# A change to a kernel

A Trainium2 kernel in Tile. Each change is traced through the code before it is run; then its result is given, and at the end why.

## The inputs

From the reference program:

~~~python
D_MODEL = 2048
BATCH = 1
SEQ = 256
DEPTH = 1
N_MIXERS = 2
N_A_LAYERS = (DEPTH + N_MIXERS - 1) // N_MIXERS
N_B_LAYERS = DEPTH // N_MIXERS
HGRN_EXPAND = 128
HGRN_HEADS = D_MODEL // HGRN_EXPAND
HGRN_KEY_DIM = HGRN_HEADS * HGRN_EXPAND
HGRN_HEAD_V = D_MODEL // HGRN_HEADS
CHUNK = 64
CONV_WIDTH = 3
FFN_DIM = 5632
EPS = 1e-6
kernel_name = "bidir_hgrn2_shortconv_convffn_hybrid"
_drawn_inputs = setup_inputs
def setup_inputs(seed: int = 0) -> dict:
    key = jax.random.key(seed)
    ks = jax.random.split(key, 16)
    D, K, F = D_MODEL, HGRN_KEY_DIM, FFN_DIM
    nrm = lambda k, shape, scale: jax.random.normal(k, shape, jnp.float32) * scale
    return {
        "x": nrm(ks[0], (BATCH, SEQ, D), 1.0),
        "hgrn_w_in": nrm(ks[1], (N_A_LAYERS, D, 3 * K + 2 * D), D ** -0.5),
        "hgrn_w_out": nrm(ks[2], (N_A_LAYERS, D, D), D ** -0.5),
        "hgrn_gnorm": 1.0 + nrm(ks[3], (N_A_LAYERS, HGRN_HEAD_V), 0.02),
        "hgrn_lower_bounds": nrm(ks[4], (2, N_A_LAYERS, K), 1.0),
        "sconv_w_in": nrm(ks[5], (N_B_LAYERS, D, 3 * D), D ** -0.5),
        "sconv_w_conv": nrm(ks[6], (N_B_LAYERS, CONV_WIDTH, D), CONV_WIDTH ** -0.5),
        "sconv_w_out": nrm(ks[7], (N_B_LAYERS, D, D), D ** -0.5),
        "ffn_w_in": nrm(ks[8], (DEPTH, D, 2 * F), D ** -0.5),
        "ffn_w_conv": nrm(ks[9], (DEPTH, CONV_WIDTH, 2 * F), CONV_WIDTH ** -0.5),
        "ffn_w_out": nrm(ks[10], (DEPTH, F, D), F ** -0.5),
        "norm_pre_mix": 1.0 + nrm(ks[11], (DEPTH, D), 0.02),
        "norm_post_mix": 1.0 + nrm(ks[12], (DEPTH, D), 0.02),
        "norm_pre_ffn": 1.0 + nrm(ks[13], (DEPTH, D), 0.02),
        "norm_post_ffn": 1.0 + nrm(ks[14], (DEPTH, D), 0.02),
    }
def setup_inputs(seed=0):
    import zlib
    import numpy as np
    out = dict(_drawn_inputs(seed))
    spreads = {}
    factors = {'hgrn_gnorm': 3.392, 'norm_post_mix': 3.532, 'norm_pre_ffn': 3.352, 'norm_post_ffn': 4.829}
    for name, (base, spread) in spreads.items():
        noise = np.random.default_rng([zlib.crc32(name.encode()), seed]).standard_normal(out[name].shape)
        drawn = base * np.exp(spread * noise) if base else spread * noise
        out[name] = __import__('jax').numpy.asarray(drawn.astype(out[name].dtype))
    for name, factor in factors.items():
        out[name] = (out[name] * factor).astype(out[name].dtype)
    return out
~~~

## The kernel

This version passes the check below.

~~~python
from collections import deque
from contextlib import ExitStack
import numpy as np
import concourse.bass as bass
import concourse.tile as tile
from concourse import mybir
from concourse._compat import with_exitstack
from concourse.masks import make_identity
F32 = mybir.dt.float32
F32R = mybir.dt.float32r
U8 = mybir.dt.uint8
AF = mybir.ActivationFunctionType
ALU = mybir.AluOpType
AX = mybir.AxisListType
P = 128
T = 256
D = 2048
KT = D // P
NH = 16
HG = 4
NG = NH // HG
FF = 5632
FT = FF // P
NJ = FF // 512
EPS = 1e-6
NLEV = 7
LOOK = 3
WARM = 18
ORDER = [(s, g) for g in range(NG - 1) for s in "qfbgv"][:-1]
ORDER += [("q", NG - 1), ("f", NG - 1), ("b", NG - 1), ("v", NG - 2), ("g", NG - 1), ("v", NG - 1)]
C_PRE = 0
C_PREF = C_PRE + KT
C_GN = C_PREF + KT
C_LB = C_GN + 1
C_CW = C_LB + 2 * NH
C_END = C_CW + 3 * 2 * FT
@with_exitstack
def encoder_layer(
    ctx: ExitStack,
    tc: tile.TileContext,
    x: bass.AP,
    w_in: bass.AP,
    w_o: bass.AP,
    w_up: bass.AP,
    w_dn: bass.AP,
    par: bass.AP,
    post: bass.AP,
    masks: bass.AP,
    out: bass.AP,
):
    nc = tc.nc
    V, S, G = nc.vector, nc.scalar, nc.gpsimd
    def pool(stack, name, bufs=1, **kw):
        return stack.enter_context(tc.tile_pool(name=name, bufs=bufs, **kw))
    const = pool(ctx, "const")
    small = pool(ctx, "small")
    wraw = pool(ctx, "wraw", 3)
    wspl = pool(ctx, "wspl", 4)
    astack = ExitStack()
    acts = pool(astack, "acts", side="right")
    ps_g = pool(ctx, "ps_g", 6, space=bass.MemoryType.PSUM)
    ps_t = pool(ctx, "ps_t", 2, space=bass.MemoryType.PSUM)
    def stile(n, name):
        return small.tile([P, n], F32, name=name, tag=name)
    prm = const.tile([P, C_END], F32, name="prm")
    ident = const.tile([P, P], F32, name="ident")
    mneg = const.tile([P, 2 * HG], F32, name="mneg")
    r1 = const.tile([P, T], F32, name="rt", tag="rt")
    x_v = x.rearrange("(m p) d -> p m d", p=P)
    out_v = out.rearrange("(m p) d -> p m d", p=P)
    chunks = []
    chunks += [(w_in, 4 * "qfbvg".index(s) + g, 4) for s, g in ORDER]
    chunks += [(w_o, n, 4) for n in range(4)]
    C_UP = len(chunks)
    chunks += [(w_up, c, 4) for j in range(NJ) for c in (j, NJ + j)]
    chunks += [(w_dn, n, NJ) for n in range(4)]
    subs = [(ci, s) for ci, (_, _, nkg) in enumerate(chunks) for s in range(2 * nkg)]
    raws, parts = {}, {}
    at = {"prep": 0, "use": 0, "chunk": 0, "load": 0}
    soon, later, extra = deque(), deque(), []
    def step():
        if soon or later:
            (soon or later).popleft()()
    def load(pieces=1):
        ci, s = subs[at["load"]]
        wd, c, _ = chunks[ci]
        raw = wraw.tile([P, 4, 512], F32, name="raw", tag="raw")
        src = wd[c, s // 2].rearrange("p (k n) -> p k n", n=512)
        w = 4 // pieces
        raws[ci, s // 2] = raw
        at["load"] += 2
        for i in range(pieces):
            nc.sync.dma_start(raw[:, w * i : w * i + w], src[:, w * i : w * i + w])
            yield
    def prep(upto):
        while at["prep"] < min(upto, len(subs)):
            i = at["prep"]
            if at["load"] <= i:
                list(load())
            ci, s = subs[i]
            src = raws[ci, s // 2][:, 2 * (s % 2) : 2 * (s % 2) + 2, :]
            pl, sfx = (extra[0], str(s)) if ci == C_UP - 1 and s >= 2 * chunks[ci][2] - 4 else (wspl, "")
            hi = pl.tile([P, 2, 512], F32R, name="whi", tag="whi" + sfx)
            lo = pl.tile([P, 2, 512], F32R, name="wlo", tag="wlo" + sfx)
            for j in [slice(0, 1), slice(1, 2)] if i == 0 else [slice(0, 2)]:
                S.copy(hi[:, j], src[:, j])
                V.tensor_tensor(lo[:, j], src[:, j], hi[:, j].bitcast(F32), op=ALU.subtract)
            parts[ci, s] = (hi, lo)
            at["prep"] += 1
    nop = lambda: None
    def flush():
        while soon or later:
            step()
    def gemm(xx, order="plain", need=None, pre=None, mid=None):
        ci = at["chunk"]
        at["chunk"] += 1
        nsub = 2 * chunks[ci][2]
        base = subs.index((ci, 0))
        both = lambda r: [(s, m) for s in r for m in range(2)]
        each = lambda r: [(s, m) for m in range(2) for s in r]
        if order == "plain":
            seq = both(range(nsub))
        elif order == "head":
            seq = each(range(4)) + both(range(4, nsub))
        else:
            seq = both(range(nsub - 4)) + each(range(nsub - 4, nsub))
        ps = [ps_g.tile([P, 512], F32, name="pg", tag="pg") for _ in range(2)]
        for s, m in seq:
            if s == need:
                flush()
            if pre and m == 0:
                pre(s)
            if order == "head" and s < 4:
                ahead = 4 + m * s
            elif order == "tail" and s >= nsub - 4 - LOOK:
                late = s - (nsub - 4)
                ahead = nsub + (min(0, 2 * late) if late < 0 else late + 1 if m == 0 else 4)
            else:
                ahead = s + (LOOK if ci else 1)
            prep(base + ahead)
            hi, lo = parts[ci, s]
            for j in range(2):
                k = 2 * s + j
                a, b = (xx[:, k, i, m * P : (m + 1) * P] for i in range(2))
                mm = nc.tensor.matmul(ps[m], a, hi[:, j, :], start=(k == 0), stop=False)
                if j == 0 and (order == "head" and s < 4 or order == "tail" and m == 1 and s >= nsub - 4):
                    tc.keep_in_program_order(mm)
                nc.tensor.matmul(ps[m], a, lo[:, j, :], start=False, stop=False)
                nc.tensor.matmul(ps[m], b, hi[:, j, :], start=False, stop=(k == 2 * nsub - 1))
            if m == 1 or order == "head" and s < 4:
                step()
            if mid and (s, m) == (nsub - 1, 0):
                mid(ps)
        return ps
    def gemm_t(xx, need=None, pre=None):
        ci = at["chunk"]
        at["chunk"] += 1
        nsub = 2 * chunks[ci][2]
        base = subs.index((ci, 0))
        ps = [ps_g.tile([P, 2, T], F32, name="pg", tag="pg") for _ in range(4)]
        for s in range(nsub):
            if s == need:
                flush()
            if pre:
                pre(s)
            prep(base + s + (LOOK if ci else 1))
            hi, lo = parts[ci, s]
            for n in range(4):
                cs = slice(n * P, (n + 1) * P)
                for j in range(2):
                    k = 2 * s + j
                    nc.tensor.matmul(ps[n], hi[:, j, cs], xx[:, k], start=(k == 0), stop=False)
                    last = k == 2 * nsub - 1
                    nc.tensor.matmul(ps[n][:, 0, :], lo[:, j, cs], xx[:, k, 0, :], start=False, stop=last)
            step()
        return ps
    def rsqrt_mean(dst, ss, n):
        V.tensor_scalar(dst, ss, 1.0 / n, EPS, op0=ALU.mult, op1=ALU.add)
        G.tensor_tensor(dst, dst, mneg[:, : dst.shape[1]], op=ALU.pow)
    def spread(rs, name):
        tp = ps_t.tile([P, 2, T], F32, name="tp", tag="tp")
        for m in range(2):
            a = rs[:, m : m + 1].broadcast_to([P, P])
            nc.tensor.matmul(tp[:, 0, m * P : (m + 1) * P], a, ident, start=True, stop=True)
        S.copy(name, tp[:, 0, :])
    def two_tiles(dst_fn, srcs, after=None):
        def one(i):
            tp = ps_t.tile([P, 2, T], F32, name="tp", tag="tp")
            for j in range(2):
                for m in range(2):
                    c0 = (2 * i + j) * P
                    nc.tensor.transpose(tp[:, j, m * P : (m + 1) * P], srcs[m][:, c0 : c0 + P], ident)
            dst_fn(i, tp)
            if i == 1 and after:
                after()
        soon.extend([lambda: one(0), lambda: one(1)])
    xx = acts.tile([P, KT, 2, T], F32R, name="xx", tag="xx")
    hstack = ExitStack()
    sstack = ExitStack()
    spool = pool(sstack, "start", side="right")
    xs = spool.tile([P, 2, D], F32, name="xs")
    def load_x(a, b):
        nc.sync.dma_start(xs[:, :, a:b], x_v[:, :, a:b])
    nc.sync.dma_start(prm[:, :C_CW], par[:, :C_CW])
    load_x(0, 256)
    first = load(4)
    next(first), next(first)
    load_x(256, 512)
    list(first)
    load_x(512, 1024)
    list(load(2))
    load_x(1024, 1536)
    load_x(1536, 2048)
    make_identity(nc, ident)
    G.memset(mneg, -0.5)
    def load_rest():
        nc.sync.dma_start(prm[:, C_CW:], par[:, C_CW:])
    warm = ps_t.tile([P, 2, T], F32, name="tp", tag="tp")
    for i in range(WARM):
        nc.tensor.transpose(warm[:, 0, :P], ident, ident)
    lbr = prm[:, C_LB : C_LB + 2 * NH].rearrange("p (n l) -> p n l", l=1)
    lmx, lex, lsm = (spool.tile([P, 2 * NH], F32, name=n) for n in ("lmx", "lex", "lsm"))
    lb, lb1 = stile(2 * NH, "lb"), stile(2 * NH, "lb1")
    V.tensor_reduce(lmx, lbr, axis=AX.X, op=ALU.max)
    V.tensor_tensor(lex, lbr.rearrange("p n l -> p (n l)"), lmx, op=ALU.subtract)
    S.activation(lex, lex, AF.Exp)
    V.tensor_reduce(lsm, lex.rearrange("p (n l) -> p n l", l=1), axis=AX.X, op=ALU.add)
    V.reciprocal(lsm, lsm)
    V.tensor_tensor(lex, lex, lsm, op=ALU.mult)
    V.tensor_tensor(lb, lex, lex, op=ALU.subtract)
    V.tensor_scalar(lb1, lb, -1.0, 1.0, op0=ALU.mult, op1=ALU.add)
    def split_x(k2):
        tp = ps_t.tile([P, 2, T], F32, name="tp", tag="tp")
        for j in range(2):
            k = 2 * k2 + j
            for m in range(2):
                nc.tensor.transpose(tp[:, j, m * P : (m + 1) * P], xs[:, m, k * P : (k + 1) * P], ident)
        for j in range(2):
            k = 2 * k2 + j
            w1 = prm[:, C_PRE + k : C_PRE + k + 1]
            S.activation(xx[:, k, 0, :], tp[:, j, :], AF.Copy, scale=w1)
        for j in range(2):
            k = 2 * k2 + j
            w1 = prm[:, C_PRE + k : C_PRE + k + 1]
            V.scalar_tensor_tensor(
                xx[:, k, 1, :], tp[:, j, :], w1, xx[:, k, 0, :].bitcast(F32), op0=ALU.mult, op1=ALU.subtract
            )
    ss1, rs1 = stile(8, "ss1"), stile(2, "rs1")
    def square_x(q):
        for m in range(2):
            jk = spool.tile([P, 512], F32, name="jk", tag="jk", bufs=2)
            i = 4 * m + q
            c = slice(q * 512, (q + 1) * 512)
            tc.keep_in_program_order(S.activation(jk, xs[:, m, c], AF.Square, accum_out=ss1[:, i : i + 1]))
    def mean_x():
        sx = stile(2, "sx")
        V.tensor_reduce(sx, ss1.rearrange("p (m q) -> p m q", q=4), axis=AX.X, op=ALU.add)
        rsqrt_mean(rs1, sx, D)
        soon.extend([nop, lambda: spread(rs1, r1)])
    split_x(0)
    split_x(1)
    ps0 = gemm_t(xx, pre=lambda s: split_x(s + 2) if 2 * s + 4 < KT else None)
    soon.extend([lambda q=q: square_x(q) for q in range(4)] + [mean_x])
    ps1 = gemm_t(xx)
    load_rest()
    sstack.close()
    opool = pool(hstack, "oacts", side="right")
    oo = opool.tile([P, KT, 2, T], F32R, name="oo")
    mk = opool.tile([P, NLEV - 1, P], U8, name="mk")
    nc.sync.dma_start(mk, masks.rearrange("p (l t) -> p l t", t=P))
    rstack = ExitStack()
    hp = pool(rstack, "hgrn")
    nat = pool(rstack, "nat", 2)
    nsub_h = 2 * HG
    def silu_nat(ps, m, dst):
        sg = nat.tile([P, 512], F32, name="sg", tag="sg")
        S.activation(sg, ps[m], AF.Sigmoid, scale=rs1[:, m : m + 1])
        V.scalar_tensor_tensor(dst, ps[m], rs1[:, m : m + 1], sg, op0=ALU.mult, op1=ALU.mult)
    st = {}
    def each_token(ps, dst, r):
        for i, p in enumerate(ps):
            z = dst[:, i, :]
            S.copy(z, p[:, 1, :])
            V.tensor_tensor(z, p[:, 0, :], z, op=ALU.add)
        V.tensor_tensor(dst, dst, r[:, None, :].broadcast_to([P, len(ps), T]), op=ALU.mult)
    def do_q(g):
        ps = gemm_t(xx) if g else ps0
        qT = hp.tile([P, HG, T], F32, name="qT", tag="qT")
        each_token(ps, qT, r1)
        sg = nat.tile([P, HG, T], F32, name="qn", tag="qn")
        S.activation(sg, qT, AF.Sigmoid)
        V.tensor_tensor(qT, qT, sg, op=ALU.mult)
        st["q", g] = qT
    def do_f(g, d):
        ps = gemm_t(xx) if g or d else ps1
        sn = nat.tile([P, HG, T], F32, name="qn", tag="qn")
        each_token(ps, sn, r1)
        S.activation(sn, sn, AF.Sigmoid)
        if d == 0:
            flush()
            st["f", g] = hp.tile([P, 2, HG, T], F32, name="f", tag="f")
            st["k", g] = hp.tile([P, 2, HG, T], F32, name="ks", tag="ks")
            st["d", g] = hp.tile([P, 2, HG, T], F32, name="qs", tag="qs")
        f, kk, qq = st["f", g][:, d], st["k", g][:, d], st["d", g][:, 1 - d]
        def put():
            for h in range(HG):
                c = d * NH + g * HG + h
                V.tensor_scalar(
                    f[:, h, :], sn[:, h, :], lb1[:, c : c + 1], lb[:, c : c + 1], op0=ALU.mult, op1=ALU.add
                )
        def rest():
            V.tensor_scalar(kk, f, -1.0, 1.0, op0=ALU.mult, op1=ALU.add)
            V.tensor_tensor(qq, st["q", g], f, op=ALU.mult)
        soon.extend([put, rest])
    def cut(t, off, dims):
        return bass.AP(t.tensor, t.offset + off, [list(t.ap[0])] + dims)
    def halves(t, m, c0=0, n=HG * T):
        return cut(t, c0, [[2 * m, n // (2 * m)], [HG * T + m, 2], [1, m]])
    def do_scores(g):
        q, ks, qs = st["q", g], st["k", g], st["d", g]
        Sd = hp.tile([P, nsub_h, P], F32, name="Sd", tag="Sd", bufs=2)
        So = [hp.tile([P, HG, P], F32, name="So", tag=f"So{d}", bufs=2) for d in range(2)]
        st["S", g] = (Sd, So)
        bp = [st["f", g]]
        kc = [None]
        def diag(i):
            if i == 0:
                kc[0] = hp.tile([P, HG, T], F32, name="kc", tag="kc")
                V.tensor_tensor(kc[0], ks[:, 0], ks[:, 1], op=ALU.add)
            sc = ps_t.tile([P, HG, P], F32, name="sc", tag="tp")
            for j in range(HG):
                h, b = (HG * i + j) // 2, (HG * i + j) % 2
                sl = slice(b * P, (b + 1) * P)
                nc.tensor.matmul(sc[:, j, :], kc[0][:, h, sl], q[:, h, sl], start=True, stop=True)
            V.tensor_tensor(
                Sd[:, HG * i : HG * i + HG, :], sc, ident[:, None, :].broadcast_to([P, HG, P]), op=ALU.mult
            )
            if i == 1:
                gather(1)
        def gather(m):
            kc[0] = hp.tile([P, HG, T], F32, name="kc", tag="kc")
            S.copy(kc[0].rearrange("p h (n two m) -> p (h n) two m", two=2, m=m), halves(ks, m))
        def level(lev):
            m = 1 << lev
            scs = []
            for i in range(2):
                sc = ps_t.tile([P, HG, P], F32, name="sc", tag="tp")
                for j in range(HG):
                    h, b = (HG * i + j) // 2, (HG * i + j) % 2
                    sl = slice(b * P, (b + 1) * P)
                    r = halves(qs, m, h * T + b * P, P)
                    nc.tensor.matmul(sc[:, j, :], kc[0][:, h, sl], r, start=True, stop=True)
                scs.append(sc)
            w = HG * T // m
            act = lambda t: cut(t, 0, [[HG * T + m, 2], [2 * m, w // 2], [1, m]])
            V.tensor_tensor(act(ks), act(ks), cut(bp[0], 1, [[w - 1, 2], [2, w // 2], [0, m]]), op=ALU.mult)
            if lev < NLEV - 1:
                gather(2 * m)
            V.tensor_tensor(act(qs), act(qs), cut(bp[0], w + 1, [[-(w + 1), 2], [2, w // 2], [0, m]]), op=ALU.mult)
            if lev < NLEV - 1:
                nbp = hp.tile([P, 2, w // 2], F32, name="bp", tag=f"bp{lev}")
                bv = cut(bp[0], 0, [[2, w], [1, 2]])
                V.tensor_tensor(nbp.rearrange("p d n -> p (d n)"), bv[:, :, 0], bv[:, :, 1], op=ALU.mult)
                bp[0] = nbp
            for i, sc in enumerate(scs):
                sd = Sd[:, HG * i : HG * i + HG, :]
                if lev == NLEV - 1:
                    S.copy(sd[:m, :, m:], sc[:m, :, m:])
                    S.copy(sd[m:, :, :m], sc[m:, :, :m])
                else:
                    V.copy_predicated(sd, mk[:, lev, None, :].broadcast_to([P, HG, P]), sc)
        def across(d):
            sc = ps_t.tile([P, HG, P], F32, name="sc", tag="tp")
            s0, t0 = d * P, (1 - d) * P
            for h in range(HG):
                nc.tensor.matmul(
                    sc[:, h, :], ks[:, d, h, s0 : s0 + P], qs[:, 1 - d, h, t0 : t0 + P], start=True, stop=True
                )
            S.copy(So[d], sc)
        later.extend([lambda: diag(0), lambda: diag(1)])
        later.extend([lambda lev=lev: level(lev) for lev in range(NLEV)])
        later.extend([lambda: across(0), lambda: across(1)])
    def do_g(g):
        ps = gemm(xx)
        sg = [nat.tile([P, 512], F32, name="gg", tag=f"gg{m}", bufs=1) for m in range(2)]
        for m in range(2):
            silu_nat(ps, m, sg[m])
        st["g", g] = sg
    def do_v(g):
        ps = gemm(xx)
        v = hp.tile([P, 2, 512], F32, name="v", tag="v")
        for m in range(2):
            S.activation(v[:, m, :], ps[m], AF.Copy, scale=rs1[:, m : m + 1])
        st["v", g] = v
    def do_o(g):
        (Sd, So), v, sg = st["S", g], st["v", g], st["g", g]
        og = []
        def one(b):
            o = ps_t.tile([P, HG, P], F32, name="sc", tag="tp")
            for h in range(HG):
                cs = slice(h * P, (h + 1) * P)
                nc.tensor.matmul(o[:, h, :], Sd[:, 2 * h + b, :], v[:, b, cs], start=True, stop=False)
                nc.tensor.matmul(o[:, h, :], So[1 - b][:, h, :], v[:, 1 - b, cs], start=False, stop=True)
            sso = small.tile([P, HG], F32, name="sso", tag="sso", bufs=2)
            sq = nat.tile([P, 512], F32, name="sg", tag="sg")
            for h in range(HG):
                S.activation(sq[:, h * P : (h + 1) * P], o[:, h, :], AF.Square, accum_out=sso[:, h : h + 1])
            ro = small.tile([P, HG], F32, name="ro", tag="ro", bufs=2)
            rsqrt_mean(ro, sso, P)
            t = nat.tile([P, 512], F32, name="og", tag="og")
            for h in range(HG):
                cs = slice(h * P, (h + 1) * P)
                V.scalar_tensor_tensor(t[:, cs], o[:, h, :], ro[:, h : h + 1], sg[b][:, cs], op0=ALU.mult, op1=ALU.mult)
            og.append(t)
        gn = prm[:, C_GN : C_GN + 1]
        def put(i, tp):
            sl = slice(g * HG + 2 * i, g * HG + 2 * i + 2)
            S.activation(oo[:, sl, 0, :], tp, AF.Copy, scale=gn)
            V.scalar_tensor_tensor(
                oo[:, sl, 1, :], tp, gn, oo[:, sl, 0, :].bitcast(F32), op0=ALU.mult, op1=ALU.subtract
            )
        soon.extend([lambda: one(0), lambda: one(1)])
        two_tiles(put, og)
    for part, g in ORDER:
        if part == "q":
            do_q(g)
        elif part == "f":
            do_f(g, 0)
        elif part == "b":
            do_f(g, 1)
            do_scores(g)
        elif part == "g":
            do_g(g)
        else:
            do_v(g)
            do_o(g)
    ps0 = gemm(oo, need=6)
    rstack.close()
    xpool = pool(ctx, "xpool")
    x2 = xpool.tile([P, 2, D], F32, name="x2")
    bstack = ExitStack()
    bpool = pool(bstack, "bpool", side="right")
    wp = bpool.tile([P, D], F32, name="wp")
    mw = bpool.tile([P, 2, D], F32, name="mw")
    nc.sync.dma_start(wp, post[0:1, :].broadcast_to([P, D]))
    nc.sync.dma_start(x2, x_v)
    def project(xx_, sfx, ps0, wp, mw, jp, done):
        ss = stile(8, "ss" + sfx)
        part = stile(2, "part" + sfx)
        rs = stile(2, "rs" + sfx)
        def take(n, m, ps):
            cs = slice(n * 512, (n + 1) * 512)
            jk = jp.tile([P, 512], F32, name="jk", tag="jk", bufs=2)
            i = 4 * m + n
            S.activation(jk, ps[m], AF.Square, accum_out=ss[:, i : i + 1])
            if n == 3:
                r = rs[:, m : m + 1]
                V.tensor_scalar(r, ss[:, i : i + 1], 1.0 / D, part[:, m : m + 1], op0=ALU.mult, op1=ALU.add)
                G.tensor_tensor(r, r, mneg[:, :1], op=ALU.pow)
            V.tensor_tensor(mw[:, m, cs], ps[m], wp[:, cs], op=ALU.mult)
            if n == 3:
                done(m, r)
        for n in range(4):
            if n < 3:
                ps = ps0 if n == 0 else gemm(xx_)
                take(n, 0, ps)
            else:
                V.tensor_reduce(part, ss.rearrange("p (m q) -> p m q", q=4)[:, :, :3], axis=AX.X, op=ALU.add)
                V.tensor_scalar(part, part, 1.0 / D, EPS, op0=ALU.mult, op1=ALU.add)
                ps = gemm(xx_, "tail", mid=lambda ps: take(3, 0, ps))
            take(n, 1, ps)
    hh = acts.tile([P, KT, 2, T], F32R, name="hh", tag="xx")
    ss2, sx2, rs2 = stile(8, "ss2"), stile(2, "sx2"), stile(2, "rs2")
    def mix_done(m, rs):
        ms = slice(m * P, (m + 1) * P)
        def add(n):
            cs = slice(n * 512, (n + 1) * 512)
            V.scalar_tensor_tensor(x2[:, m, cs], mw[:, m, cs], rs, x2[:, m, cs], op0=ALU.mult, op1=ALU.add)
        def split(n):
            if n < 3:
                add(n + 1)
            tp = ps_t.tile([P, 4, P], F32, name="tp", tag="tp")
            for j in range(4):
                nc.tensor.transpose(tp[:, j, :], x2[:, m, n * 512 + j * P : n * 512 + (j + 1) * P], ident)
            for j in range(4):
                k = 4 * n + j
                w1 = prm[:, C_PREF + k : C_PREF + k + 1]
                S.activation(hh[:, k, 0, ms], tp[:, j, :], AF.Copy, scale=w1)
            for j in range(4):
                k = 4 * n + j
                w1 = prm[:, C_PREF + k : C_PREF + k + 1]
                V.scalar_tensor_tensor(
                    hh[:, k, 1, ms], tp[:, j, :], w1, hh[:, k, 0, ms].bitcast(F32), op0=ALU.mult, op1=ALU.subtract
                )
        def square(n):
            jk = bpool.tile([P, 512], F32, name="jk", tag="jk", bufs=2)
            i = 4 * m + n
            c = slice(n * 512, (n + 1) * 512)
            tc.keep_in_program_order(S.activation(jk, x2[:, m, c], AF.Square, accum_out=ss2[:, i : i + 1]))
        sp[m] = [lambda n=n: split(n) for n in range(4)]
        sq[m] = [lambda n=n: square(n) for n in range(4)]
        add(0)
        if m == 0:
            soon.extend([nop] + sp[0][:2] + [nop])
        else:
            soon.extend([nop, sp[1][0], sp[1][1], sp[0][2], sp[1][2], sp[0][3], sp[1][3]])
            soon.extend([lambda n=n: (sq[0][n](), sq[1][n]()) for n in range(4)])
    sp, sq = {}, {}
    extra.append(bpool)
    project(oo, "m", ps0, wp, mw, bpool, mix_done)
    ps0 = gemm(hh, "head")
    flush()
    V.tensor_reduce(sx2, ss2.rearrange("p (m q) -> p m q", q=4), axis=AX.X, op=ALU.add)
    rsqrt_mean(rs2, sx2, D)
    r2 = const.tile([P, T], F32, name="rt", tag="rt")
    spread(rs2, r2)
    bstack.close()
    hstack.close()
    gpool = pool(ctx, "gpool")
    gg = gpool.tile([P, FT, 2, T], F32R, name="gg")
    cstack = ExitStack()
    cp = pool(cstack, "cp")
    fn = pool(cstack, "fn", 2)
    def up(c, done):
        ps = gemm_t(hh) if c else ps0
        acc = cp.tile([P, 4, T], F32, name="acc", tag="acc", bufs=2)
        def put(i, tp):
            for j in range(2):
                ct = 4 * c + 2 * i + j
                cw = [prm[:, C_CW + 3 * ct + r : C_CW + 3 * ct + r + 1] for r in range(3)]
                a, z = acc[:, 2 * i + j, :], tp[:, j, :]
                S.activation(a, z, AF.Copy, scale=cw[1])
            for j in range(2):
                ct = 4 * c + 2 * i + j
                cw = [prm[:, C_CW + 3 * ct + r : C_CW + 3 * ct + r + 1] for r in range(3)]
                a, z = acc[:, 2 * i + j, :], tp[:, j, :]
                V.scalar_tensor_tensor(a[:, 1:T], z[:, 0 : T - 1], cw[0], a[:, 1:T], op0=ALU.mult, op1=ALU.add)
                V.scalar_tensor_tensor(a[:, 0 : T - 1], z[:, 1:T], cw[2], a[:, 0 : T - 1], op0=ALU.mult, op1=ALU.add)
        if c == 0:
            un = [fn.tile([P, 512], F32, name="un", tag="un") for _ in range(2)]
            for m in range(2):
                S.activation(un[m], ps[m], AF.Copy, scale=rs2[:, m : m + 1])
            two_tiles(put, un, lambda: done(acc))
            return
        z = [fn.tile([P, 2, T], F32, name="un", tag="un") for _ in range(2)]
        for i in range(2):
            each_token(ps[2 * i : 2 * i + 2], z[i], r2)
        soon.extend([lambda: put(0, z[0]), lambda: put(1, z[1]), lambda: done(acc)])
    for j in range(NJ):
        gate = []
        def gate_done(a, gate=gate):
            S.activation(a, a, AF.Silu)
            gate.append(a)
        def val_done(a, gate=gate, j=j):
            sl = slice(4 * j, 4 * j + 4)
            V.tensor_tensor(a, gate[0], a, op=ALU.mult)
            S.copy(gg[:, sl, 0, :], a)
            V.tensor_tensor(gg[:, sl, 1, :], a, gg[:, sl, 0, :].bitcast(F32), op=ALU.subtract)
        up(j, gate_done)
        up(NJ + j, val_done)
    ps0 = gemm(gg, need=20)
    cstack.close()
    astack.close()
    dpool = pool(ctx, "dpool")
    wp2 = dpool.tile([P, D], F32, name="wp2")
    fw = dpool.tile([P, 2, D], F32, name="fw")
    nc.sync.dma_start(wp2, post[1:2, :].broadcast_to([P, D]))
    def ffn_done(m, rs):
        for n in range(4):
            cs = slice(n * 512, (n + 1) * 512)
            V.scalar_tensor_tensor(fw[:, m, cs], fw[:, m, cs], rs, x2[:, m, cs], op0=ALU.mult, op1=ALU.add)
            nc.sync.dma_start(out_v[:, m, cs], fw[:, m, cs])
    project(gg, "f", ps0, wp2, fw, dpool, ffn_done)
def _masks():
    s, t = np.arange(P)[:, None], np.arange(P)[None, :]
    m = [1 << lev for lev in range(NLEV - 1)]
    mk = np.stack([(s // (2 * i) == t // (2 * i)) & (s // i != t // i) for i in m], axis=1)
    return mk.astype(np.uint8).reshape(P, -1)
def _lay(inputs):
    f = lambda n: np.asarray(inputs[n])
    w_in, w_o = f("hgrn_w_in")[0], f("hgrn_w_out")[0]
    w_up, w_dn = f("ffn_w_in")[0], f("ffn_w_out")[0]
    def tiles(w):
        k, n = w.shape
        w = w.reshape(k // 512, 4, P, n // 512, 512).transpose(3, 0, 2, 1, 4)
        return np.ascontiguousarray(w).reshape(n // 512, k // 512, P, 4 * 512)
    cw = f("ffn_w_conv")[0].reshape(3, 2 * FT, P).transpose(2, 1, 0).reshape(P, -1)
    lbd = f("hgrn_lower_bounds")[:, 0].reshape(2, NH, P).transpose(2, 0, 1).reshape(P, -1)
    par = np.concatenate(
        [
            f("norm_pre_mix")[0].reshape(KT, P).T,
            f("norm_pre_ffn")[0].reshape(KT, P).T,
            f("hgrn_gnorm")[0][:, None],
            lbd,
            cw,
        ],
        axis=1,
    )
    post = np.concatenate([f("norm_post_mix"), f("norm_post_ffn")], axis=0)
    c = np.ascontiguousarray
    return {
        "x": c(f("x")[0]),
        "w_in": tiles(w_in),
        "w_o": tiles(w_o),
        "w_up": tiles(w_up),
        "w_dn": tiles(w_dn),
        "par": c(par),
        "post": c(post),
        "masks": _masks(),
    }
def kernel(**inputs):
    import concourse.bacc as bacc
    from concourse.bass_utils import run_bass_kernel_spmd
    nc = bacc.Bacc("TRN2", target_bir_lowering=False, num_devices=1)
    arrays, args = {}, []
    for name, a in _lay(inputs).items():
        arrays[f"in_{name}"] = a
        args.append(nc.dram_tensor(f"in_{name}", a.shape, mybir.dt.from_np(a.dtype), kind="ExternalInput").ap())
    args.append(nc.dram_tensor("out_0", (T, D), F32, kind="ExternalOutput").ap())
    with tile.TileContext(nc, schedule_with_timeline_sim=True) as tc:
        encoder_layer(tc, *args)
    r = run_bass_kernel_spmd(nc, [arrays], core_ids=[0])
    return r.results[0]["out_0"].reshape(1, T, D)
~~~

## The check

Each version is built for the chip and then run in the instruction-level simulator with its race detector on. The run must end, and the outputs must be finite and agree with the reference within bounds. A version can fail by a data race, a semaphore race, a deadlock, NaN or inf, wrong values, a read of memory that it has not written, or a refusal by the build. The simulator fills memory that was never written with NaN and refuses most reads of bytes that still belong to an earlier tile. Tile gives a tile its slot at its first write; tiles of one tag take their slots in the order in which the code first writes them, while other ready work may be reordered; a deadlock over slots is found when the kernel is built. The race detector takes semaphore waits and drains, with what follows from them, as order. Queue order serves between TensorE's matmuls and transposes, except in the row-tile case below; on another engine it does not order a compute instruction's write after an earlier compute instruction's read, whatever the distance. It also counts as data races, when nothing orders them, two engines on one PSUM bank and 32-partition quadrant, reads included; two matmuls from different row tiles of one tiling mode into one bank and quadrant; and two Pool instructions in which different Q7 cores both read or both write the same 16 partitions, the cores being counted from each operand's start partition. A wait on an engine's compute instruction covers its earlier compute instructions. Most reads of SBUF or PSUM bytes last written under another tensor's name are refused, padding included.

## Change 1, to the kernel above

~~~diff
--- before.py
+++ after.py
@@ -108,6 +108,10 @@
             parts[ci, s] = (hi, lo)
             at["prep"] += 1
     nop = lambda: None
+    def mm(out, a, b, **kw):
+        return tc.keep_in_program_order(nc.tensor.matmul(out, a, b, **kw))
+    def tr(out, a):
+        return tc.keep_in_program_order(nc.tensor.transpose(out, a, ident))
     def flush():
         while soon or later:
             step()
@@ -142,11 +146,9 @@
             for j in range(2):
                 k = 2 * s + j
                 a, b = (xx[:, k, i, m * P : (m + 1) * P] for i in range(2))
-                mm = nc.tensor.matmul(ps[m], a, hi[:, j, :], start=(k == 0), stop=False)
-                if j == 0 and (order == "head" and s < 4 or order == "tail" and m == 1 and s >= nsub - 4):
-                    tc.keep_in_program_order(mm)
-                nc.tensor.matmul(ps[m], a, lo[:, j, :], start=False, stop=False)
-                nc.tensor.matmul(ps[m], b, hi[:, j, :], start=False, stop=(k == 2 * nsub - 1))
+                mm(ps[m], a, hi[:, j, :], start=(k == 0), stop=False)
+                mm(ps[m], a, lo[:, j, :], start=False, stop=False)
+                mm(ps[m], b, hi[:, j, :], start=False, stop=(k == 2 * nsub - 1))
             if m == 1 or order == "head" and s < 4:
                 step()
             if mid and (s, m) == (nsub - 1, 0):
@@ -169,9 +171,9 @@
                 cs = slice(n * P, (n + 1) * P)
                 for j in range(2):
                     k = 2 * s + j
-                    nc.tensor.matmul(ps[n], hi[:, j, cs], xx[:, k], start=(k == 0), stop=False)
+                    mm(ps[n], hi[:, j, cs], xx[:, k], start=(k == 0), stop=False)
                     last = k == 2 * nsub - 1
-                    nc.tensor.matmul(ps[n][:, 0, :], lo[:, j, cs], xx[:, k, 0, :], start=False, stop=last)
+                    mm(ps[n][:, 0, :], lo[:, j, cs], xx[:, k, 0, :], start=False, stop=last)
             step()
         return ps
     def rsqrt_mean(dst, ss, n):
@@ -181,19 +183,19 @@
         tp = ps_t.tile([P, 2, T], F32, name="tp", tag="tp")
         for m in range(2):
             a = rs[:, m : m + 1].broadcast_to([P, P])
-            nc.tensor.matmul(tp[:, 0, m * P : (m + 1) * P], a, ident, start=True, stop=True)
+            mm(tp[:, 0, m * P : (m + 1) * P], a, ident, start=True, stop=True)
         S.copy(name, tp[:, 0, :])
-    def two_tiles(dst_fn, srcs, after=None):
+    def two_tiles(dst_fn, srcs, queue, after=None):
         def one(i):
             tp = ps_t.tile([P, 2, T], F32, name="tp", tag="tp")
             for j in range(2):
                 for m in range(2):
                     c0 = (2 * i + j) * P
-                    nc.tensor.transpose(tp[:, j, m * P : (m + 1) * P], srcs[m][:, c0 : c0 + P], ident)
+                    tr(tp[:, j, m * P : (m + 1) * P], srcs[m][:, c0 : c0 + P])
             dst_fn(i, tp)
             if i == 1 and after:
                 after()
-        soon.extend([lambda: one(0), lambda: one(1)])
+        queue.extend([lambda: one(0), lambda: one(1)])
     xx = acts.tile([P, KT, 2, T], F32R, name="xx", tag="xx")
     hstack = ExitStack()
     sstack = ExitStack()
@@ -217,7 +219,7 @@
         nc.sync.dma_start(prm[:, C_CW:], par[:, C_CW:])
     warm = ps_t.tile([P, 2, T], F32, name="tp", tag="tp")
     for i in range(WARM):
-        nc.tensor.transpose(warm[:, 0, :P], ident, ident)
+        tr(warm[:, 0, :P], ident)
     lbr = prm[:, C_LB : C_LB + 2 * NH].rearrange("p (n l) -> p n l", l=1)
     lmx, lex, lsm = (spool.tile([P, 2 * NH], F32, name=n) for n in ("lmx", "lex", "lsm"))
     lb, lb1 = stile(2 * NH, "lb"), stile(2 * NH, "lb1")
@@ -234,7 +236,7 @@
         for j in range(2):
             k = 2 * k2 + j
             for m in range(2):
-                nc.tensor.transpose(tp[:, j, m * P : (m + 1) * P], xs[:, m, k * P : (k + 1) * P], ident)
+                tr(tp[:, j, m * P : (m + 1) * P], xs[:, m, k * P : (k + 1) * P])
         for j in range(2):
             k = 2 * k2 + j
             w1 = prm[:, C_PRE + k : C_PRE + k + 1]
@@ -331,7 +333,7 @@
             for j in range(HG):
                 h, b = (HG * i + j) // 2, (HG * i + j) % 2
                 sl = slice(b * P, (b + 1) * P)
-                nc.tensor.matmul(sc[:, j, :], kc[0][:, h, sl], q[:, h, sl], start=True, stop=True)
+                mm(sc[:, j, :], kc[0][:, h, sl], q[:, h, sl], start=True, stop=True)
             V.tensor_tensor(
                 Sd[:, HG * i : HG * i + HG, :], sc, ident[:, None, :].broadcast_to([P, HG, P]), op=ALU.mult
             )
@@ -349,7 +351,7 @@
                     h, b = (HG * i + j) // 2, (HG * i + j) % 2
                     sl = slice(b * P, (b + 1) * P)
                     r = halves(qs, m, h * T + b * P, P)
-                    nc.tensor.matmul(sc[:, j, :], kc[0][:, h, sl], r, start=True, stop=True)
+                    mm(sc[:, j, :], kc[0][:, h, sl], r, start=True, stop=True)
                 scs.append(sc)
             w = HG * T // m
             act = lambda t: cut(t, 0, [[HG * T + m, 2], [2 * m, w // 2], [1, m]])
@@ -373,13 +375,14 @@
             sc = ps_t.tile([P, HG, P], F32, name="sc", tag="tp")
             s0, t0 = d * P, (1 - d) * P
             for h in range(HG):
-                nc.tensor.matmul(
+                mm(
                     sc[:, h, :], ks[:, d, h, s0 : s0 + P], qs[:, 1 - d, h, t0 : t0 + P], start=True, stop=True
                 )
             S.copy(So[d], sc)
-        later.extend([lambda: diag(0), lambda: diag(1)])
-        later.extend([lambda lev=lev: level(lev) for lev in range(NLEV)])
-        later.extend([lambda: across(0), lambda: across(1)])
+        later.extend([nop, lambda: (diag(0), diag(1))])
+        for lev in range(NLEV):
+            later.extend([nop, lambda lev=lev: level(lev)])
+        later.extend([nop, lambda: (across(0), across(1))])
     def do_g(g):
         ps = gemm(xx)
         sg = [nat.tile([P, 512], F32, name="gg", tag=f"gg{m}", bufs=1) for m in range(2)]
@@ -399,8 +402,8 @@
             o = ps_t.tile([P, HG, P], F32, name="sc", tag="tp")
             for h in range(HG):
                 cs = slice(h * P, (h + 1) * P)
-                nc.tensor.matmul(o[:, h, :], Sd[:, 2 * h + b, :], v[:, b, cs], start=True, stop=False)
-                nc.tensor.matmul(o[:, h, :], So[1 - b][:, h, :], v[:, 1 - b, cs], start=False, stop=True)
+                mm(o[:, h, :], Sd[:, 2 * h + b, :], v[:, b, cs], start=True, stop=False)
+                mm(o[:, h, :], So[1 - b][:, h, :], v[:, 1 - b, cs], start=False, stop=True)
             sso = small.tile([P, HG], F32, name="sso", tag="sso", bufs=2)
             sq = nat.tile([P, 512], F32, name="sg", tag="sg")
             for h in range(HG):
@@ -419,8 +422,8 @@
             V.scalar_tensor_tensor(
                 oo[:, sl, 1, :], tp, gn, oo[:, sl, 0, :].bitcast(F32), op0=ALU.mult, op1=ALU.subtract
             )
-        soon.extend([lambda: one(0), lambda: one(1)])
-        two_tiles(put, og)
+        later.extend([nop, lambda: one(0), lambda: one(1), nop])
+        two_tiles(put, og, later)
     for part, g in ORDER:
         if part == "q":
             do_q(g)
@@ -481,7 +484,7 @@
                 add(n + 1)
             tp = ps_t.tile([P, 4, P], F32, name="tp", tag="tp")
             for j in range(4):
-                nc.tensor.transpose(tp[:, j, :], x2[:, m, n * 512 + j * P : n * 512 + (j + 1) * P], ident)
+                tr(tp[:, j, :], x2[:, m, n * 512 + j * P : n * 512 + (j + 1) * P])
             for j in range(4):
                 k = 4 * n + j
                 w1 = prm[:, C_PREF + k : C_PREF + k + 1]
@@ -540,7 +543,7 @@
             un = [fn.tile([P, 512], F32, name="un", tag="un") for _ in range(2)]
             for m in range(2):
                 S.activation(un[m], ps[m], AF.Copy, scale=rs2[:, m : m + 1])
-            two_tiles(put, un, lambda: done(acc))
+            two_tiles(put, un, soon, lambda: done(acc))
             return
         z = [fn.tile([P, 2, T], F32, name="un", tag="un") for _ in range(2)]
         for i in range(2):
~~~

### Trace

**Step 1. The hunks in order.**
- New helpers `mm` and `tr` wrap every TensorE matmul and transpose in `tc.keep_in_program_order`. Operands are unchanged.
- `gemm`: the selective pin goes, and all three matmuls use `mm`. PSUM tag `pg`, 6 slots.
- `gemm_t`: the same, two matmuls.
- `spread`, `two_tiles`: pinned. `two_tiles` gains a `queue` argument.
- `warm`, `split_x`: pinned through `tr`; PSUM tag `tp`, 2 slots.
- `diag`, `level`, `across`: pinned. The entries of `later` become 18: a `nop` before each of nine jobs, with the two `diag` calls in one job and the two `across` calls in one job.
- `do_o`: pinned. Its work moves from `soon` to `later`: `nop, one(0), one(1), nop`, then two transposes through `two_tiles(put, og, later)`. Tags read later than before: `v`, `gg0`, `gg1`, `Sd`, `So0`, `So1`. Tags written later: `tp`, `sso`, `sg`, `ro`, `og`, `oo`.
- `mix_done.split`: pinned. `up` passes `soon`.

**Step 2. Do the helpers trace at all?** `gemm` once bound a local `mm`; that assignment is removed, so `mm(ps[m], a, ...)` resolves to the closure. `tr(out, a)` reads `ident`, a tile created above it and filled by `make_identity` before the first `tr`. Both callers of `two_tiles` pass the new argument: `two_tiles(put, og, later)` and `two_tiles(put, un, soon, lambda: done(acc))`. Shapes and memories of the operands are as before. Nothing here stops the trace.

**Step 3. The two-slot `ps_t` ring under merged jobs.** `(diag(0), diag(1))` takes two `tp` tiles, each consumed by its `V.tensor_tensor` into `Sd`; `gather(1)` follows in `diag(1)`. `(across(0), across(1))` takes two, each drained by `S.copy(So[d], sc)`. `level` already held two in `scs`. Third tiles wait on consumers traced earlier, so this ring alone makes no cycle.

**Step 4. The queue, first trip.** Each hgrn `gemm` or `gemm_t` has `nsub = 8` and calls `step()` 8 times; `step` takes `soon` before `later`. After b0, `soon` has 2 (`put`, `rest`) and `later` has 18.
- g0: `put`, `rest`, `nop`, diag, `nop`, level 0, `nop`, level 1. 12 remain.
- v0: levels 2 to 5 with their nops. 4 remain; `do_o(0)` adds 6, making 10.
- q1: `nop`, level 6, `nop`, across, `nop`, `one(0)`, `one(1)`, `nop`. 2 remain.
- f1: both transposes, then `flush()` finds nothing.

Does any single-slot tile get its next writer before its last reader is traced? `qT` of group 1 is written after q1's gemm, with diag and `rest` of group 0 past. `f`, `ks`, `qs` follow f1's `flush()`. `gg0` and `gg1` of group 1 are written after g1's gemm, and `one(0)`, `one(1)` of group 0 ran in q1. `v` of group 1 comes after that. The first trip is in order.

**Step 5. Middle trip.** Group 1 has the same order q, f, b, g, v, followed by q2, so the counts repeat: 12 after g1, 4 plus 6 after v1, 2 after q2, 0 after f2. `one(0)` and `one(1)` of group 1 run in q2, before g2 writes `gg0`, `gg1`. This trip closes as well.

**Step 6. Last trip, where `ORDER` changes.** The tail is b2, g2, q3, f3, b3, v2, g3, v3.
- g2: 12 remain; `gg0(2)`, `gg1(2)` are written.
- q3: levels 2 to 5; 4 remain.
- f3: level 6 and across; queue empty; `flush()` idle; `soon` gets 2.
- b3: those 2 run; then 2 in `soon`, 18 in `later`.
- v2: `put`, `rest`, diag, levels 0 and 1 with nops; 12 remain. `v(2)` is written. `do_o(2)` appends 6 **behind** group 3's scores: 18.
- g3: 8 steps take levels 2 to 5. 10 remain: `nop`, level 6, `nop`, across, `nop`, `one(0)`, `one(1)`, `nop`, two transposes.

Now `do_g(3)` runs `silu_nat(ps, m, sg[m])` into tiles of tag `gg0` and `gg1`, declared `bufs=1`. Their only slots hold `gg0(2)` and `gg1(2)`. The readers of those are `V.scalar_tensor_tensor(t[:, cs], o[:, h, :], ro[:, h : h + 1], sg[b][:, cs], ...)` in `one(0)` and `one(1)` of group 2, still in the queue. `do_g` calls `gemm(xx)` with `need=None`, so no `flush()` intervenes. In the old code `do_o(2)` sat in `soon`, so both ran within g3's gemm.

**Step 7. Can reordering save it?** The write of `gg0(3)` may wait while other ready work passes. TensorE does not need `gg0(3)`: v3's gemm takes two more `pg` slots of 6, and its steps trace level 6, across, `one(0)`, `one(1)`. So the matmuls of `one(0)` are not blocked by the pin itself. What else does `one(0)` need? It writes `sq = nat.tile([P, 512], F32, name="sg", tag="sg")`, and tag `sg` of `nat` has 2 slots. `silu_nat` in g3 uses the same tag: `sg = nat.tile([P, 512], F32, name="sg", tag="sg")` for m = 0 and m = 1. Those two tiles precede `sq` in code order, and tiles of one tag are first written in that order. They fill both slots.

Following the edges:
- `sq` of `one(0)` needs one of the two silu `sg` tiles released.
- Each is released only after its `V.scalar_tensor_tensor` into `gg0(3)` or `gg1(3)`.
- `gg0(3)` needs `gg0(2)` released, so the product in `one(0)` must have run; `gg1(3)` needs `one(1)`, whose own `sq` comes after that of `one(0)`.
- The product in `one(0)` reads `ro`, made by `rsqrt_mean(ro, sso, P)`, and `sso` is the accumulator output of the `AF.Square` activation that writes `sq`.

This is a closed ring through ScalarE, VectorE and GpSimd and the tags `sg`, `gg0` and `gg1`. No schedule that honours first-write order breaks it.

**Step 8. Remaining places.** `v(3)` is written after v3's gemm, whose 8 steps include `one(0)` and `one(1)` of group 2, so tag `v` is not part of the ring. After v3, 2 plus 6 jobs remain. `gemm(oo, need=6)` pops the group 2 transposes at s = 0 and 1, before `oo` heads 8 to 11 are read at s = 4 and 5; `flush()` at s = 6 covers heads 12 to 15. The FFN queue is untouched. These would hold if the build got that far.

**Step 9. Weighing.** One fault stands: `do_o(2)` queued behind group 3's score levels leaves the readers of `gg0(2)`, `gg1(2)` after the writers of `gg0(3)`, `gg1(3)`, and the two-slot `sg` tag closes the cycle. It does not depend on timing and is met while slots are assigned, before any value is computed. The forecast is a deadlock reported by the build.

Verdict before the run: it deadlocks (chance of passing: 3 in 100).

### Result

The version deadlocked.

~~~text
DeadlockException: Deadlock detected!
Tile gg_4231 (needed by I-4235, InstTensorScalarPtr from kernel.py::280) is waiting for a slot of tag 'gg0' of pool 'nat' (bufs=1); all of that tag's slots are held by gg_3151.
Tile gg_4232 (needed by I-4238, InstTensorScalarPtr from kernel.py::280) is waiting for a slot of tag 'gg1' of pool 'nat' (bufs=1); all of that tag's slots are held by gg_3152.
Tile sg_4381 (needed by I-4382, InstActivation from kernel.py::410) is waiting for a slot of tag 'sg' (without tag= or offset=, a tile's tag is its name) of pool 'nat' (bufs=2); all of that tag's slots are held by sg_4233, sg_4236.
Tile raw_4694 (needed by I-4695, InstDMACopy from kernel.py::93) is waiting for a slot of tag 'raw' (without tag= or offset=, a tile's tag is its name) of pool 'wraw' (bufs=3); all of that tag's slots are held by raw_4504, raw_4561, raw_4632.
Tile whi_4522 (needed by I-4524, InstTensorCopy from kernel.py::106) is waiting for a slot of tag 'whi' (without tag= or offset=, a tile's tag is its name) of pool 'wspl' (bufs=4); all of that tag's slots are held by whi_4435, whi_4458, whi_4481, whi_4506.
If the tiles on a line above must be live at the same time, raise bufs= for their tag or give some of them another tag.
  line 623, in kernel: with tile.TileContext(nc, schedule_with_timeline_sim=True) as tc:
~~~

## Trying a fix

Steps 6 and 7 found this fault. `gg_4231` and `gg_4232` are group 3's gates, blocked by `gg_3151` and `gg_3152`; `sg_4381` is group 2's square, blocked by `sg_4233` and `sg_4236`. Group 2's output must overtake group 3's scores, its own scores being complete.

~~~diff
--- before.py
+++ after.py
@@ -423,6 +423,7 @@
                 oo[:, sl, 1, :], tp, gn, oo[:, sl, 0, :].bitcast(F32), op0=ALU.mult, op1=ALU.subtract
             )
-        later.extend([nop, lambda: one(0), lambda: one(1), nop])
-        two_tiles(put, og, later)
+        queue = soon if g == NG - 2 else later
+        queue.extend([nop, lambda: one(0), lambda: one(1), nop])
+        two_tiles(put, og, queue)
     for part, g in ORDER:
         if part == "q":
~~~

In g3 the six `soon` jobs run first, so both readers of group 2's gates precede the new gates and their `sg` tiles. Then `later` holds 10 after g3 and 2 after v3, plus 6 from `do_o(3)`. The output gemm takes six and its flush at s = 6 takes the last transposes before heads 12 to 15. No tile is added. The remaining risk is a fault in the fully pinned part after group 3, which the deadlock hid. Chance of passing: 88 in 100.

The patched version passed the check.

The pass bears out that group 2's place in the queue closed the ring, and shows no second fault behind the deadlock; each hunk alone is unproven, and the patched version was not run on a chip. The patch cures the fault but gives up the deferral of group 2's output. "Group 2's output must overtake" is too strong: it is enough here that `one(0)` and `one(1)` of group 2 are traced before group 3's gates. By the edges of step 7, a second slot each for `gg0` and `gg1`, or a third for `sg`, would also open the ring; neither was run, and whether SBUF has the room was not tried.

## Why change 1 failed

The rule that decides the case is given under "The check": a tile takes its slot at its first write, and tiles of one tag are first written in code order. A blocked first write therefore also holds up a later tile of its inputs' tag when those inputs hold all of the tag's slots, however ready the later work is. Before the change, `soon.extend([lambda: one(0), lambda: one(1)])` protected these lines, since `step` empties `soon` before it touches the score levels.

On a chip. The build stops while the instructions are being ordered, so no program exists and nothing reaches a chip.

The trace in hindsight. The forecast was right. Steps 6 and 7 decided it, the first by the count of steps and the second by the two `sg` slots. The result settles that reordering does not escape through tag `sg`. Step 8's view of the later places is supported only by the patched version's pass, where the queue near the end differs: 2 score entries, not 2 transposes, remain before `do_o(3)` adds its six.

To carry over. When deferred work moves to a lower-priority queue, count the steps left before the next writer that needs the slot of a tile that this work reads, separately for the iteration where the order of parts changes. Then check whether the deferred work itself waits on that blocked writer: through a slot that the writer's inputs hold, as here, or through any other slot or order that is freed only after the write.
